# A change to a kernel

A Trainium2 kernel in Tile. Each change is traced through the code before it is run; then its result is given, and at the end why.

## The inputs

From the reference program:

~~~python
D_MODEL = 1024
BATCH = 1
SEQ = 1024
DEPTH = 1
GRID_W = 64
CTX_LEN = 256
N_HEADS = 8
HEAD_DIM = 64
ATTN_W = N_HEADS * HEAD_DIM
WIN_ROWS_MAX = 8
WIN_COLS = 16
FOURIER_GROUPS = 4
FOURIER_GROUP_DIM = 64
FOURIER_W = FOURIER_GROUPS * FOURIER_GROUP_DIM
CONV_W = 256
CONV_K = 31
N_BRANCHES = 3
NORM_EPS = 1e-6
IN_SIZES = (ATTN_W,) * 4 + (FOURIER_W,) * 2 + (CONV_W,) * 3 + (D_MODEL,) * N_BRANCHES
IN_W = sum(IN_SIZES)
kernel_name = 'hybrid_natten_fourier_conformer_prefix_block'
_drawn_inputs = setup_inputs
def setup_inputs(seed: int = 0) -> dict:
    key = jax.random.key(seed)
    ks = jax.random.split(key, 20)
    def nrm(k, shape, s):
        return jax.random.normal(k, shape, jnp.float32) * s
    return {
        'x': nrm(ks[0], (BATCH, SEQ, D_MODEL), 1.0),
        'c': nrm(ks[1], (BATCH, D_MODEL), 1.0),
        'ctx': nrm(ks[2], (BATCH, CTX_LEN, D_MODEL), 1.0),
        'c_ctx': nrm(ks[3], (D_MODEL,), 1.0),
        'w_mod': nrm(ks[4], (DEPTH, D_MODEL, 3 * D_MODEL), 0.5 * D_MODEL ** -0.5),
        'b_mod': nrm(ks[5], (DEPTH, 3 * D_MODEL), 0.01),
        'g_pre': 1.0 + nrm(ks[6], (DEPTH, D_MODEL), 0.02),
        'g_post': 1.0 + nrm(ks[7], (DEPTH, D_MODEL), 0.02),
        'w_in': nrm(ks[8], (DEPTH, D_MODEL, IN_W), D_MODEL ** -0.5),
        'rpb': nrm(ks[9], (DEPTH, N_HEADS, 2 * WIN_ROWS_MAX - 1, 2 * WIN_COLS - 1), 0.5),
        'w_four': nrm(ks[10], (DEPTH, FOURIER_W, FOURIER_W), FOURIER_W ** -0.5),
        'conv_dw': nrm(ks[11], (DEPTH, CONV_K, CONV_W), CONV_K ** -0.5),
        'conv_db': nrm(ks[12], (DEPTH, CONV_W), 0.01),
        'conv_ln_g': 1.0 + nrm(ks[13], (DEPTH, CONV_W), 0.02),
        'conv_ln_b': nrm(ks[14], (DEPTH, CONV_W), 0.01),
        'w_pw': nrm(ks[15], (DEPTH, CONV_W, CONV_W), CONV_W ** -0.5),
        'p_attn': nrm(ks[16], (DEPTH, ATTN_W, D_MODEL), ATTN_W ** -0.5),
        'p_four': nrm(ks[17], (DEPTH, FOURIER_W, D_MODEL), FOURIER_W ** -0.5),
        'p_conv': nrm(ks[18], (DEPTH, CONV_W, D_MODEL), CONV_W ** -0.5),
        'w_out': nrm(ks[19], (DEPTH, D_MODEL, D_MODEL), D_MODEL ** -0.5),
    }
def setup_inputs(seed=0):
    import zlib
    import numpy as np
    out = dict(_drawn_inputs(seed))
    spreads = {}
    factors = {'b_mod': 5.172,
     'g_pre': 6.523,
     'g_post': 25.982,
     'rpb': 5.323,
     'conv_db': 50.985,
     'conv_ln_g': 39.654,
     'conv_ln_b': 64.0}
    for name, (base, spread) in spreads.items():
        noise = np.random.default_rng([zlib.crc32(name.encode()), seed]).standard_normal(out[name].shape)
        drawn = base * np.exp(spread * noise) if base else spread * noise
        out[name] = jnp.asarray(drawn.astype(out[name].dtype))
    for name, factor in factors.items():
        out[name] = (out[name] * factor).astype(out[name].dtype)
    return out
~~~

## The kernel

This version passes the check below. Parts that the changes do not touch are left out, as marked.

~~~python
import math
from contextlib import ExitStack
import numpy as np
import concourse.bass as bass
import concourse.tile as tile
from concourse import mybir
from concourse._compat import with_exitstack
from concourse.masks import make_identity
F32 = mybir.dt.float32
F32R = mybir.dt.float32r
BF16 = mybir.dt.bfloat16
AF = mybir.ActivationFunctionType
ALU = mybir.AluOpType
PSUM = bass.MemoryType.PSUM
DRAM = bass.MemoryType.DRAM
P = 128
D = 1024
T = 1024
TC = 256
KT = D // P
EPS = 1e-6
OFF = 1.0e30
BIG = 3.0e38
GW = 64
ROWS = T // GW
CONV_K = 31
PADL = CONV_K // 2
RPB_R0 = 5
RPB_ROWS = 26
RPB_PITCH = 32
# ... lines 31 to 33 left out
COL_BSH, COL_BSC, COL_GPRE, COL_C, COL_DB, COL_LG, COL_LB, COL_DW = 0, 8, 16, 24, 40, 42, 44, 46
NCOL = COL_DW + 2 * CONV_K
def dap(ap, offset, dims):
    return bass.AP(tensor=ap.tensor, offset=ap.offset + offset, ap=dims)
def f32(ap):
    return ap.bitcast(F32)
@with_exitstack
def block_kernel(ctx: ExitStack, tc: tile.TileContext, x, ctxt, wmodp, wgate,
# ... lines 42 to 44 left out
    def after(later, earlier):
        tc.add_manual_dep(later.ins, earlier.ins.name,
                          mybir.DependencyInfo(mybir.DependencyClass.NoSync, mybir.DependencyReason.DATA),
                          reason="issue order")
    def pools(stack, **kw):
        return stack.enter_context(tc.tile_pool(reuse_waits="tile", **kw))
    dpool = ctx.enter_context(tc.tile_pool(name="dpool", bufs=1, space=DRAM))
    vd = dpool.tile([T + TC, D], F32, name="vd")
    fcd = dpool.tile([8, P, T], F32, name="fcd")
    thd = dpool.tile([16, P, T], F32, name="thd")
    wsd = dpool.tile([8, P, 1024], F32, name="wsd")
    cst = ctx.enter_context(tc.tile_pool(name="cst", bufs=1))
    wp = ctx.enter_context(tc.tile_pool(name="wp", bufs=2))
    hstack = ctx.enter_context(ExitStack())
    hp = pools(hstack, name="hp", bufs=1)
    colt = cst.tile([P, NCOL], F32, name="colt")
    sp.dma_start(colt, cols)
    ident = cst.tile([P, P], F32, name="ident")
    make_identity(nc, ident)
    mhalf = cst.tile([P, 1], F32, name="mhalf")
    pool.memset(mhalf, -0.5)
    ones = cst.tile([P, P], F32, name="ones")
    pool.memset(ones, 1.0)
    hb = cst.tile([P, 4], F32, name="hb")
    dve.tensor_scalar(out=hb, in0=colt[:, COL_LG:COL_LG + 4], scalar1=0.5, scalar2=None, op0=ALU.mult)
    hh = [hp.tile([P, T], F32R, tag=f"hh{k}", name=f"hh{k}") for k in range(KT)]
    hl = [hp.tile([P, T], F32R, tag=f"hl{k}", name=f"hl{k}") for k in range(KT)]
    def split(src, hi, lo, lo_eng=None):
        return act.copy(hi, src), (lo_eng or pool).tensor_tensor(out=lo, in0=src, in1=f32(hi), op=ALU.subtract)
    wq = []
    held = []
    state = {"raw": 0, "spl": 0, "grain": 2}
    def wreq(ap, k, n, parts=1, lo=None):
        wq.append([ap, k, n, None, None, None, parts, lo])
        return len(wq) - 1
    def emit_raw(i):
        while state["raw"] <= min(i, len(wq) - 1):
            e = wq[state["raw"]]
            t = wp.tile([P, e[1], e[2]], F32, tag="raw", bufs=2, name=f"raw{state['raw']}")
            sp.dma_start(t, e[0])
            e[3] = t
            state["raw"] += 1
    def emit_split(i):
        while state["spl"] <= min(i, len(wq) - 1):
# ... lines 89 to 94 left out
            e[4] = wp.tile([P, e[1], e[2]], F32R, tag="whi", name=f"whi{j}")
            e[5] = wp.tile([P, e[1], e[2]], F32R, tag="wlo", name=f"wlo{j}")
# ... lines 97 to 103 left out
    def wget(i):
        emit_split(i)
        emit_raw(i + 1)
        emit_split(i + 1)
        emit_raw(i + 2)
        return wq[i][4], wq[i][5]
    def wcol(c0, parts=1):
        return wreq(w_in[:, c0:c0 + P].rearrange("(k p) c -> p k c", p=P), KT, P, parts)
    def mm3(ps, wh, wl, mh, ml, start, stop, **kw):
        pe.matmul(ps, wh, mh, start=start, stop=False, **kw)
        pe.matmul(ps, wh, ml, start=False, stop=False, **kw)
        pe.matmul(ps, wl, mh, start=False, stop=stop, **kw)
    def tokens_half(pm, wh, wl, half):
        ps = pm.tile([P, 512], F32, tag="m", name="ps")
        s = slice(half * 512, half * 512 + 512)
        for k in range(KT):
            mm3(ps, wh[:, k], wl[:, k], hh[k][:, s], hl[k][:, s], k == 0, k == KT - 1)
            if (k + 1) % state["grain"] == 0 and k < KT - 1:
                yield None
        yield ps
    def run(gen):
        ps = None
        for v in gen:
            if v is not None:
                ps = v
        return ps
    def wv(ch, kk):
        return wreq(w_in[kk * 512:(kk + 1) * 512, V0 + ch * 256:V0 + ch * 256 + 256]
                    .rearrange("(k p) c -> p k c", p=P), 4, 256, 2, [pool, pool if (ch, kk) == (1, 1) else dve])
    def wdft(m, ch):
        return wreq(m[:, ch * 256:(ch + 1) * 256].rearrange("(k p) c -> p k c", p=P), 4, 256, 2, None)
# ... lines 135 to 152 left out
    i_p = [0] * 8
    plan = [["s0", "q1"], ["k2", "q2"], ["k3", "q3"], ["g2", "g3"]]
    for what in sum(plan, []) + ["s1"]:
        n = int(what[1])
# ... lines 157 to 181 left out
    H = (slice(0, 512), slice(512, 1024))
    def wide(tag, name):
        return wp.tile([P, KT, P], F32, tag=tag, name=name).rearrange("p k c -> p (k c)")
    sct = p0.tile([P, KT, 32], F32, name="sct")
    pool.memset(sct, 0.0)
    cth2 = p0.tile([P, 2 * KT], F32, name="cth2")
# ... lines 188 to 192 left out
    sel = p0.tile([P, 2], F32, name="sel")
# ... lines 194 to 200 left out
    mods = [cst.tile([P, 2, KT], F32, name=f"mods{v}") for v in range(2)]
    sv, av, svc, avc = mods[0][:, 0], mods[0][:, 1], mods[1][:, 0], mods[1][:, 1]
    def mod_load(a):
        for kk in range(KT // 2):
            t = wts[a, kk] = pz.tile([P, D], F32, tag="wmod", name="wt", bufs=8)
            sp.dma_start(t, wmodp[(a * KT // 2 + kk) * P:(a * KT // 2 + kk + 1) * P, :])
    def mod_rows(a):
        mps[a] = (ps0.tile([P, 512], F32, tag="c2_1", name="mps", bufs=1) if a < 2 else
                  pst0.tile([P, 512], F32, tag="tp", name="mps"))
        for k in range(KT):
            j = 32 * (k % 4)
            pe.matmul(mps[a][j:j + 32], sct[:, k], wts[a, k // 2][:, k % 2 * 512:k % 2 * 512 + 512],
                      start=k < 4, stop=k >= 4)
        r = mrow[a] = p0.tile([P, 512], F32, tag="mrow", name="mrow", bufs=1)
        act.copy(r, mps[a])
    def mod_cols(a):
        r = mrow[a]
        ps = pst0.tile([P, 4, 2], F32, tag="tp", name="mc")
        for q in range(4):
            pe.matmul(ps[:, q], r[:, q * P:(q + 1) * P], sel, start=True, stop=True)
        ks = slice(2 * a, 2 * a + 2)
        for v in range(2):
            dve.tensor_tensor(out=mods[v][:, :, ks], in0=ps.rearrange("p (s q) v -> p s q v", s=2)[:, :, :, v],
                              in1=colt[:, 0:2 * KT].rearrange("p (s k) -> p s k", s=2)[:, :, ks], op=ALU.add)
            dve.tensor_tensor(out=mods[v][:, 1, ks], in0=mods[v][:, 1, ks],
                              in1=colt[:, COL_GPRE + 2 * a:COL_GPRE + 2 * a + 2], op=ALU.mult)
    def norm_load(src, i, pl):
        xt = pl.tile([P, D], F32, tag=f"x{i}", name=f"x{i}")
        sp.dma_start(xt, src[i * P:(i + 1) * P, :])
        return xt
    def norm_scale(xt, pl, jp, jtag, eng=None):
        jk = jp.tile([P, D], F32, tag=jtag, name="sq", bufs=1)
        ms = pl.tile([P, 1], F32, tag="ms", name="ms", bufs=3)
# ... lines 234 to 236 left out
        else:
            ss = pl.tile([P, 1], F32, tag="ss", name="ss", bufs=3)
            act.activation(jk, xt, AF.Square, accum_out=ss)
            dve.tensor_scalar(out=ms, in0=ss, scalar1=1.0 / D, scalar2=EPS, op0=ALU.mult, op1=ALU.add)
        rs = pl.tile([P, 1], F32, tag="rs", name="rs", bufs=3)
# ... lines 242 to 246 left out
    def w0_load(k):
        w0[k] = [pz.tile([P, 384], F32, tag="w0r", name="wr", bufs=4)]
        sp.dma_start(w0[k][0], w_in[k * P:(k + 1) * P, CA0:CA0 + 384])
    def w0_split(k, lo=None):
        w0[k] += [pz.tile([P, 384], F32R, tag=f"w0{x}", name=f"w0{x}", bufs=4) for x in "hl"]
        split(*w0[k], lo)
    xT = {}
    def turn_bank(k, h):
        tag = {2: "c0_1", 3: "c1_1", 4: "c0_0", 5: "c1_0", 6: "c0_1", 7: "c1_1"}.get(k) if h == 0 else None
        return (ps0.tile([P, 512], F32, tag=tag, name="tp", bufs=1) if tag else
                pst0.tile([P, 512], F32, tag="tp", name="tp"))
    def turn_out(k, tp, eng):
        xT[k, 0] = p0.tile([P, 512], F32, name=f"xT{k}")
        if eng is act:
            act.copy(xT[k, 0], tp)
        else:
            dve.tensor_copy(xT[k, 0], tp)
    def turn(k, h, eng=None):
        tp = turn_bank(k, h)
        for i in range(4):
            pe.transpose(tp[:, i * P:(i + 1) * P], xts[h * 4 + i][:, k * P:(k + 1) * P], ident)
        if h == 0:
            turn_out(k, tp, eng)
        else:
            xT[k, h] = tp
            h_part(k, h)
    def h_part(k, h):
        src, t = xT[k, h], pz.tile([P, 512], F32, tag="h32", name="h32", bufs=3)
        act.activation(hh[k][:, H[h]], src, AF.Identity, scale=av[:, k:k + 1], bias=sv[:, k:k + 1])
        dve.tensor_scalar(out=t, in0=src, scalar1=av[:, k:k + 1], scalar2=sv[:, k:k + 1], op0=ALU.mult, op1=ALU.add)
        dve.tensor_tensor(out=hl[k][:, H[h]], in0=t, in1=f32(hh[k][:, H[h]]), op=ALU.subtract)
    def c_part(k, h):
        _, wh, wl = w0[k]
        if k == 0:
            for c in range(3):
                c_ps[c][h] = ps0.tile([P, 512], F32, tag=f"c{c}_{h}", name=f"c{c}_{h}", bufs=1)
# ... lines 283 to 290 left out
    def scales(i, eng=None):
        return norm_scale(xts[i], p0, p0 if eng is None else pz, "sq" if eng is None else "junk", eng)
# ... lines 293 to 388 left out
    UE, UW = 529, 1060
    u = [cv.tile([P, UW], F32, tag=f"u{c}", name=f"u{c}") for c in range(2)]
    cacc = [cva.tile([P, T + 2], F32, name=f"cacc{c}") for c in range(2)]
# ... lines 392 to 395 left out
    def glu(c, h, ca, cb):
        th = gt.tile([P, 512], F32, tag="gth", name="th")
        act.activation(th, cb, AF.Tanh, scale=0.5)
        dst = u[c].rearrange("p (r x) -> p r x", r=2)[:, :, 7 + 256 * h:263 + 256 * h]
        th, ca = (v.rearrange("p (x r) -> p r x", r=2) for v in (th, ca))
        dve.scalar_tensor_tensor(out=dst, in0=th, scalar=1.0, in1=ca, op0=ALU.add, op1=ALU.mult)
    dwt = colt[:, COL_DW:COL_DW + 2 * CONV_K]
    dve.tensor_scalar(out=dwt, in0=dwt, scalar1=0.5, scalar2=None, op0=ALU.mult)
    def wk(c, k):
        return dwt[:, c * CONV_K + k:c * CONV_K + k + 1]
    wsum2 = cv.tile([P, 2, 16], F32, name="wsum2")
# ... lines 407 to 410 left out
    cb_ = cv.tile([P, 512], F32, tag="cb_", name="cb_")
    def fir(acc, src, ws, n, first=None):
        for k, w in enumerate(ws):
            v = src[:, k:k + n]
            if k > 0:
                tc.keep_in_program_order(dve.scalar_tensor_tensor(
                    out=acc, in0=v, scalar=w, in1=acc, op0=ALU.mult, op1=ALU.add))
            elif first is None:
                dve.tensor_scalar(out=acc, in0=v, scalar1=w, scalar2=None, op0=ALU.mult)
            else:
                dve.scalar_tensor_tensor(out=acc, in0=v, scalar=w, in1=first, op0=ALU.mult, op1=ALU.subtract)
            yield
# ... lines 423 to 426 left out
        yield from fir(pa, ue, [wk(c, k) for k in range(0, CONV_K, 2)], 513)
        yield from fir(cb_, uo, [wk(c, k) for k in range(1, CONV_K, 2)], 512)
# ... lines 429 to 437 left out
    ca1 = [cv.tile([P, 512], F32, tag=f"ca1{h}", name=f"ca1{h}") for h in range(2)]
# ... lines 439 to 441 left out
    def conv_all():
        for c in range(2):
            yield from conv_gen(c)
    conv = conv_all()
    def taps(n):
        for _ in range(n):
            next(conv, None)
# ... lines 449 to 452 left out
    kctx = [kcp.tile([P, 2, TC], F32R, name=f"kctx{p}") for p in range(4)]
    bx = ExitStack()
    hcp = pools(bx, name="hcp", bufs=1)
    ch_ = [hcp.tile([P, TC], F32R, name=f"ch{k}") for k in range(KT)]
    cl_ = [hcp.tile([P, TC], F32R, name=f"cl{k}") for k in range(KT)]
    yf = [hcp.tile([P, T], F32, name=f"yf{m}") for m in range(2)]
    fa = pools(bx, name="fa", bufs=1)
    uts = [fa.tile([P, T], F32, tag=f"fold{c}", name=f"ut{c}") for c in range(2)]
# ... lines 461 to 465 left out
    def defer(n, f):
        if now[0] is None:
            f()
        else:
            later.append((now[0] + n, f))
    def put_k(dst, ps, s):
        for h_, (a, b) in enumerate(((0, 64), (64, 0))):
            act.activation(dst[a:a + 64, h_, s], ps[a:a + 64], AF.Copy, scale=-0.125)
            def low(h_=h_, a=a, b=b):
                dve.scalar_tensor_tensor(out=dst[b:b + 64, h_, s], in0=ps[a:a + 64], scalar=-0.125,
                                         in1=f32(dst[a:a + 64, h_, s]), op0=ALU.mult, op1=ALU.subtract)
            defer(1 + h_, low)
    def gate_tile(wi, pmx, tmp, pre, post):
        wh, wl = wget(wi)
        for h in range(2):
# ... lines 481 to 483 left out
            th = tmp.tile([P, 512], F32, tag="gth", name="th")
            act.activation(th, ps, AF.Tanh, scale=0.5)
            s = slice(h * 512, h * 512 + 512)
            def gate(th=th, ps=ps, s=s):
                dve.scalar_tensor_tensor(out=th, in0=th, scalar=1.0, in1=ps, op0=ALU.add, op1=ALU.mult)
                pool.tensor_tensor(out=post(s), in0=pre(s), in1=th, op=ALU.mult)
            defer(1, gate)
            yield
    def col_tile(wi, use):
        wh, wl = wget(wi)
        for h in range(2):
            for v in tokens_half(pm, wh, wl, h):
                if v is not None:
                    use(h, v)
                yield
    vcount = []
    def vtag():
        vcount.append(0)
        i = len(vcount) % 4
        return {"tag": "vs", "bufs": 2} if i < 2 else {"tag": ("e32", "o32")[i - 2], "bufs": 1}
    def value_part(ch, wi, tiles):
        wh, wl = wget(i_v[ch][wi])
        for t in range(10):
# ... lines 507 to 515 left out
            if wi == 1 and t % 2 == 1:
                for i in range(2):
                    vs = hb2["p"].tile([P, 2, 4, 64], F32R, **vtag(), name="vs")
# ... lines 519 to 523 left out
    def context_keys(p):
        wh, wl = wget(i_kc[p])
        ps = pm.tile([P, 256], F32, tag="m", name="ps")
        for k in range(KT):
            mm3(ps, wh[:, k], wl[:, k], ch_[k], cl_[k], k == 0, k == KT - 1)
            if k == 3:
                yield
        put_k(kctx[p], ps, slice(0, TC))
        yield
    def dft_part(ch, i, eo):
        wh, wl = wget(i_dft[ch][i])
        eo.append(pm.tile([P, 2, 256], F32, tag="m", name="eo"))
# ... lines 536 to 542 left out
        for m in range(2):
            pse, pso = eo[0][:, m], eo[1][:, m]
            es = b2.tile([P, 256], F32, tag="es", name="es")
# ... lines 546 to 554 left out
    def put_th(row):
        def use(h, v):
            th = gt.tile([P, 512], F32, tag="gth", name="th")
            act.activation(th, v, AF.Tanh, scale=0.5)
            sp.dma_start(thd[row][:, h * 512:h * 512 + 512], th)
        return use
    hb2 = {}
    def main_b():
# ... lines 563 to 565 left out
        for what in border:
            n = int(what[1])
            if what[0] == "v":
                if what[2] == "0":
                    tiles = [pm.tile([P, 2, 256], F32, tag="m", name="ps") for _ in range(5)]
# ... lines 571 to 583 left out
    def adv(n):
        for _ in range(n):
            next(main, None)
            tap["acc"] += tap["rate"]
            while tap["acc"] >= 1.0:
                tap["acc"] -= 1.0
                taps(1)
# ... lines 591 to 593 left out
    def ln_tile(what, i, dt=F32):
        return ln["p"].tile([P, 512], dt, tag=f"{what}{i % 2}", name=what)
    def pair_sum(i, v0, v1):
        t, hi, lo = ln_tile("oh", i), ln_tile("eh", i, F32R), ln_tile("el", i, F32R)
        dve.tensor_tensor(out=t, in0=v0, in1=v1, op=ALU.add)
        split(t, hi, lo, dve)
        return hi, lo
    def channel_norm():
        omat = ln["p"].tile([P, P], F32R, tag="h_bc", name="omat")
        act.activation(omat, ones, AF.Copy, scale=1.0 / 256.0)
        vs8 = cva.tile([P, 8], F32, name="vs8")
        rs8 = cva.tile([P, 8], F32, name="rs8")
# ... lines 606 to 610 left out
        for h, s in enumerate(halves):
            mean = pm.tile([P, 512], F32, tag="m", name="mean")
# ... lines 613 to 622 left out
        for h in range(2):
            pv_ = pm.tile([P, 4, 2], F32, tag="m", name="pv_")
# ... lines 625 to 637 left out
        for h, s in enumerate(halves):
            rsb.append(pm.tile([P, 512], F32, tag="m", name="rsb"))
            pe.matmul(rsb[h], ones, dgs[h], start=True, stop=True)
            zz.append([])
            for c in range(2):
# ... lines 643 to 650 left out
                zz[h].append([(cv if t[0] == "c" else ln["p"]).tile([P, 512], F32R, tag=t, name="zz") for t in p_])
# ... lines 652 to 654 left out
        yc = [cv.tile([P, UW], F32, tag=f"u{m}", name=f"yc{m}")[:, 0:T] for m in range(2)]
        for h in range(2):
            for m in range(2):
                ms = slice(m * P, (m + 1) * P)
                ps = pm.tile([P, 512], F32, tag="m", name="ps")
# ... lines 660 to 679 left out
    for k in range(KT):
        adv(1)
        tp = pt_.tile([P, 256], F32, tag="t", name="tp")
        for i in range(2):
            pe.transpose(tp[:, i * P:(i + 1) * P], cts[i][:, k * P:(k + 1) * P], ident)
        h32 = cz.tile([P, 256], F32, tag="h32", name="h32")
# ... lines 686 to 693 left out
    def half_load(src, shape, tag, bp, b2, rtag=None):
        r = b2.tile(shape, F32, tag=rtag or f"cr{tag}", name=f"r_{tag}", bufs=2 if rtag else 1)
        sp.dma_start(r, src)
        hi = bp.tile(shape, F32R, tag=f"h_{tag}", name=f"h_{tag}")
        lo = bp.tile(shape, F32R, tag=f"l_{tag}", name=f"l_{tag}")
        split(r, hi, lo)
        return hi, lo
# ... lines 701 to 703 left out
    ef, of, alt = [], [], []
    def fold(c):
        ut = uts[c]
        e32 = b2.tile([P, 512], F32, tag="e32", name="e32", bufs=1)
        o32 = b2.tile([P, 512], F32, tag="o32", name="o32", bufs=1)
# ... lines 709 to 713 left out
        eh, el = bp.tile([P, 512], F32R, tag=f"eh{c}", name=f"eh{c}"), bp.tile([P, 512], F32R, tag=f"el{c}", name=f"el{c}")
        oh, ol = bp.tile([P, 512], F32R, tag=f"oh{c}", name=f"oh{c}"), bp.tile([P, 512], F32R, tag=f"ol{c}", name=f"ol{c}")
# ... lines 716 to 719 left out
    def fold_alt(c):
        ut = uts[c]
        df = b2.tile([P, 512], F32, tag="e32", name="df", bufs=1)
        a32 = b2.tile([P, 2], F32, tag="a32", name="a32")
        pool.tensor_copy(a32[:, 0:1], ut[:, 512:513])
        dve.tensor_tensor(out=df, in0=ut[:, 0:T:2], in1=ut[:, 1:T:2], op=ALU.subtract)
        dve.tensor_reduce(out=a32[:, 1:2], in_=df, axis=mybir.AxisListType.X, op=ALU.add)
        ah, al = bp.tile([P, 2], F32R, name=f"ah{c}"), bp.tile([P, 2], F32R, name=f"al{c}")
        split(a32, ah, al)
        alt.append((ah, al))
# ... lines 730 to 736 left out
    for si, (bh_, bl_) in enumerate(((bch, bcl), (bsh, bsl))):
        for k in range(2):
            ps = pt_.tile([P, 256], F32, tag="t", name="ps")
            mm3(ps, bh_, bl_, wfh[:, k], wfl[:, k], True, True)
            hi = fa.tile([P, 256], F32R, name=f"wch{si}{k}")
            lo = fa.tile([P, 256], F32R, name=f"wcl{si}{k}")
# ... lines 743 to 747 left out
    for si, (f, nm) in enumerate(((ef, "a"), (of, "b"))):
        fh = fa.tile([P, 4, 256], F32R, tag="fold0" if si else "foldbh", name=f"{nm}h")
        fl = fa.tile([P, 4, 256], F32R, tag="fold1" if si else "foldbl", name=f"{nm}l")
        for n in range(4):
            ps = pt_.tile([P, 256], F32, tag="t", name="ps")
# ... lines 753 to 762 left out
    for m in range(2):
        ps = pt_.tile([P, 2], F32, tag="t", name="ps")
# ... lines 765 to 767 left out
        ed = bp.tile([P, 3], F32, name=f"ed{m}")
# ... lines 769 to 789 left out
    WJ = (24, 32, 32, 24)
    CJ = (0, 8, 24, 40)
    MJ = (0, 1, 1, 2)
    mk = a1.tile([P, 6, 384], BF16, name="mk")
    pool.dma_start(mk, masks)
    raws = {}
    def bias_base(p, a, h_, ty):
        t = a1.tile([P, 12, 32], F32, tag=f"braw{h_}{ty}", name="braw")
        off = (2 * p + h_) * RPB_ROWS * RPB_PITCH + (RPB_R0 - 4 * a) * RPB_PITCH - 8 * ty
        sp.dma_start(t.rearrange("p a b -> p (a b)"),
                     dap(rpbp, off, [[RPB_PITCH, 8], [1, 16], [1, 384]]))
        raws[h_, ty] = t
# ... lines 802 to 805 left out
    def k_tile(p):
        kst = a1.tile([P, 2, T], F32R, tag="kst", name="kst", bufs=2)
        wh, wl = wget(i_k[p])
        for h in range(2):
            for v in tokens_half(pm, wh, wl, h):
                if v is not None:
                    put_k(kst, v, slice(h * 512, h * 512 + 512))
                yield
        kv[p] = [kst, [], None]
    def q_tile(p):
        wh, wl = wget(i_q[p])
        for h in range(2):
            qd = a1.tile([P, 2, 2, 4, P], F32R, tag="qd", name="qd", bufs=3)
# ... lines 819 to 823 left out
                def dst(q0, hl_, h_, qd=qd):
                    return qd[q0:q0 + 64, hl_, h_, :, ::-1].rearrange("p j (r c) -> p j r c", r=8)
                def high(h_, src=src, dst=dst):
                    act.copy(dst(64 * h_, 0, h_), src[h_])
                def low(h_, src=src, dst=dst, qd=qd):
                    a, b = 64 * h_, 64 - 64 * h_
                    dve.tensor_tensor(out=dst(a, 1, h_), in0=src[h_], in1=f32(dst(a, 0, h_)), op=ALU.subtract)
                    sp.dma_start(f32(qd[b:b + 64, :, h_]), f32(qd[a:a + 64, :, h_]))
# ... lines 832 to 837 left out
        vc = a1.tile([P, 2, 256], F32R, tag="vc", name="vc", bufs=2)
        sp.dma_start(f32(vc), vd[T:T + TC, p * 256:(p + 1) * 256].rearrange("(b p) e -> p b e", p=P))
        kv[p][2] = vc
    def main_l():
        yield from k_tile(0)
        yield from q_tile(0)
        yield from k_tile(1)
# ... lines 845 to 848 left out
    scf = psc.tile([P, 3, 512], F32, name="scb").rearrange("p a b -> p (a b)")
    ao_stack = ExitStack()
    aop = pools(ao_stack, name="aop", bufs=1, side="right")
    attn = [aop.tile([P, T], F32, tag="attn", name="attn0", bufs=2)]
    ag = pools(ats, name="ag", bufs=2)
    a2 = pools(ats, name="a2", bufs=2)
    def s_tile(d):
        wh, wl = wget(i_s[d][2])
        for h in range(2):
            for v in tokens_half(pm, wh, wl, h):
                if v is not None:
                    th = ag.tile([P, 512], F32, tag="gth", name="th")
                    act.activation(th, v, AF.Tanh, scale=0.5)
                    sp.dma_start(thd[d][:, h * 512:h * 512 + 512], th)
                yield
    th3 = []
    def ga_tile(p):
        if p == 3:
            wh, wl = wget(i_ga[p])
            for h in range(2):
# ... lines 869 to 871 left out
                th = a2.tile([P, 512], F32, tag="th3", name="th3")
# ... lines 873 to 880 left out
    FILL = {"k": k_tile, "q": q_tile, "s": s_tile, "g": ga_tile}
    live = {}
    biases = [a2.tile([P, 640], F32, name=f"bias{h_}", bufs=1) for h_ in range(2)]
# ... lines 884 to 886 left out
    FULL = (lambda n: slice(384 - n, 640), lambda n: slice(0, TC + n))
    WIN = (lambda n: 0, lambda n: TC)
    CTX = (lambda n: n, lambda n: 0)
    def bias_add(p, a, j, h_):
        W = WJ[j]
        n = 12 * W
        dst = biases[h_][:, WB0[h_](n)].rearrange("p (r w) -> p r w", w=W)
        pool.tensor_tensor(out=dst, in0=mk[:, a * 3 + MJ[j], 0:n].rearrange("p (r w) -> p r w", w=W),
                           in1=raws[h_, min(j, 1)][:, :, 0:W], op=ALU.subtract)
        if j % 3 == 0 and (p, a) != (3, 1):
            bias_base(p + a, 1 - a, h_, j // 3)
    def scores(p, a, j, h_):
        kst, qds, vc = kv[p]
        W, C = WJ[j], CJ[j]
        n = 12 * W
        r0 = 4 * a
        if h_ == 0:
            vt = a2.tile([P, 3, 256], F32R, tag="vt", name="vt", bufs=3)
# ... lines 905 to 918 left out
    def exps(p, a, j, h_):
        n = 12 * WJ[j]
        pr = a2.tile([P, n + TC], F32, tag="pr", name="pr", bufs=3)
        mn = a2.tile([P, 1], F32, tag="mn", name="mn", bufs=3)
        sc = scf[:, 512 - n:512 + TC] if h_ == 0 else scf[:, 512 + TC:1024 + n]
        dve.tensor_tensor_reduce(out=pr, in0=sc, in1=biases[h_][:, FULL[h_](n)], scale=1.0, scalar=BIG,
                                 op0=ALU.add, op1=ALU.min, accum_out=mn)
        live["pr", p, a, j, h_] = pr, mn
    def expo(p, a, j, h_):
        pr, mn = live["pr", p, a, j, h_]
        sums = a2.tile([P, 1], F32, tag="sums", name="sums", bufs=3)
        act.activation(pr, pr, AF.Exp, scale=-1.0, bias=mn, accum_out=sums)
        live["pr", p, a, j, h_] = pr, sums
    def norm(p, a, j, h_):
        pr, sums = live["pr", p, a, j, h_]
        rc = a2.tile([P, 1], F32, tag="rc", name="rc", bufs=3)
        dve.reciprocal(rc, sums)
        dve.tensor_scalar(out=pr, in0=pr, scalar1=rc, scalar2=None, op0=ALU.mult)
    def bands(j):
        return ((P, 0, 5),) if WJ[j] == 32 else ((4 * WJ[j], 0, 3), (P, 3, 5))
    def turn(p, a, j, h_):
        n, kw = 12 * WJ[j], 4 * WJ[j]
        pr, _ = live.pop(("pr", p, a, j, h_))
        tp = ppt.tile([P, 8, P], F32, tag="tp", name="tp")
        for b in range(5):
            w0, c0 = WIN[h_](n), CTX[h_](n)
            src = pr[:, w0 + b * kw:w0 + (b + 1) * kw] if b < 3 else pr[:, c0 + (b - 3) * P:c0 + (b - 2) * P]
            pe.transpose(tp[0:(kw if b < 3 else P), b], src, ident)
        live["tp", p, a, j, h_] = tp
    def turn_hi(p, a, j, h_):
        tp = live.pop(("tp", p, a, j, h_))
        pt = a2.tile([P, 5, 2, P], F32R, tag="pt", name="pt")
        for q, b0, b1 in bands(j):
            act.copy(pt[0:q, b0:b1, 0], tp[0:q, b0:b1])
        live["pt", p, a, j, h_] = pt, tp
    def turn_lo(p, a, j, h_):
        pt, tp = live["pt", p, a, j, h_]
        for q, b0, b1 in bands(j):
            dve.tensor_tensor(out=pt[0:q, b0:b1, 1], in0=tp[0:q, b0:b1], in1=f32(pt[0:q, b0:b1, 0]),
                              op=ALU.subtract)
    def weighted(p, a, j, h_):
        vc = kv[p][2]
        kw = 4 * WJ[j]
        vt, (pt, _) = live["vt", p, a, j], live.pop(("pt", p, a, j, h_))
        if h_ == 0:
            live["pv"] = ppv.tile([P, 2, 2, P], F32, tag="pv", name="pv")
        o = live["pv"][:, h_].rearrange("p a b -> p (a b)")
        for b in range(5):
            vv = vt[0:kw, b, h_ * P:(h_ + 1) * P] if b < 3 else vc[:, b - 3, h_ * P:(h_ + 1) * P]
            mv = pt[0:(kw if b < 3 else P), b].rearrange("p a b -> p (a b)")
            pe.matmul(o, vv, mv, start=(b == 0), stop=(b == 4))
        live["o", p, a, j, h_] = o
    def swap(p, a, j, h_):
        if h_ == 0:
            live["t"] = (a2.tile([P, 256], F32, tag="pvs", name="s_"), a2.tile([P, 256], F32, tag="pvt", name="t_"))
        lo_, hi_ = ((64, 0), (0, 64))[h_]
        act.copy(live["t"][0][hi_:hi_ + 64], live["o", p, a, j, h_][lo_:lo_ + 64])
    def join(p, a, j, h_):
        s_, t_ = live["t"]
        o = live.pop(("o", p, a, j, h_))
        hi_ = (0, 64)[h_]
        dve.tensor_tensor(out=t_[hi_:hi_ + 64], in0=o[hi_:hi_ + 64], in1=s_[hi_:hi_ + 64], op=ALU.add)
        if h_ == 0:
            return
        dst = attn[p].rearrange("p (r c) -> p r c", c=GW)[:, 8 * a:8 * a + 8, 16 * j:16 * j + 16]
        pool.tensor_tensor(out=dst, in0=t_[:, 0:P][:, ::-1].rearrange("p (r c) -> p r c", c=16),
                           in1=t_[:, P:2 * P][:, ::-1].rearrange("p (r c) -> p r c", c=16), op=ALU.add)
# ... lines 986 to 988 left out
    def fill_pair(p):
        for what in plan[p]:
            yield from FILL[what[0]](int(what[1]))
    units = [(p, a, j, h_) for p in range(4) for a in range(2) for j in range(4) for h_ in range(2)]
    NU = len(units)
# ... lines 994 to 997 left out
    for i in range(NU + 4):
        n = i % 16
        if n == 0:
            for _ in cur:
                pass
            if i < NU:
                cur, left = fill_pair(i // 16), 16 * len(plan[i // 16])
                if i > 0:
                    attn.append(aop.tile([P, T], F32, tag="attn", name=f"attn{i // 16}", bufs=2))
# ... lines 1007 to 1011 left out
        def at(lag, f):
            if 0 <= i - lag < NU:
                f(*units[i - lag])
# ... lines 1015 to 1044 left out
    mgt = [mp.tile([P, 4, T], F32, name=f"mg{i}") for i in range(2)]
# ... lines 1046 to 1050 left out
    d2 = pools(d2s, name="d2", bufs=5)
    def tmp(name):
        return d2.tile([P, 512], F32, tag="tmp", name=name)
    def slot(i, name):
        return gp.tile([P, T], F32R, tag=f"g{i}", name=name)
# ... lines 1056 to 1062 left out
    MG = (6, 5, 4, 7, 3, 2, 1, 0)
    ts = {}
    def parts(k):
        return [[f32(v) for v in bop[i][k]] for i in ((1, 1), 1, (2, 1), (2, 2))]
    def h_sums(k):
        (b11, l11), (b12, l12), _, (b22, l22) = parts(k)
        for n in (1, 2, 3, 0):
            i = 4 * k + (n - 1) % 4
            ts[n, k] = mg[MG[i // 2]][:, H[i % 2]]
        t0, t1, t2, t3 = (ts[n, k] for n in range(4))
        dve.tensor_tensor(out=t0, in0=b12, in1=l12, op=ALU.add)
        dve.tensor_tensor(out=t2, in0=b22, in1=l22, op=ALU.add)
        dve.tensor_tensor(out=t1, in0=t0, in1=b11, op=ALU.subtract)
        dve.tensor_tensor(out=t1, in0=t1, in1=l11, op=ALU.subtract)
        dve.tensor_tensor(out=t3, in0=t2, in1=t0, op=ALU.subtract)
        dve.tensor_tensor(out=t2, in0=t2, in1=t1, op=ALU.subtract)
    def h_last(k):
        b21, l21 = parts(k)[2]
        t2 = ts[4, k] = ts[2, k]
        dve.tensor_tensor(out=t2, in0=b21, in1=t2, op=ALU.subtract)
        dve.tensor_tensor(out=t2, in0=t2, in1=l21, op=ALU.add)
    def h_split(n, *ks):
        for k in ks:
            split(ts[n, k], *bop[n][k], dve)
    ops = {}
    NP = len(pairs)
    def wtile(nm):
        return [wp.tile([P, KT, P], F32R, tag=t, name=nm) for t in ("whi", "wlo")]
    def put(n, name, src, hl_, j):
        dst = [v[:, 4 * j:4 * j + 4] for v in hl_]
        split(src, *dst, dve)
        ops[n, name] = dst
    def blocks(n):
        if n >= NP:
            c0, c1 = ((n - NP + 4 * i) * P for i in range(2))
            return (mgt[0][:, :, c0:c0 + P], mgt[1][:, :, c0:c0 + P],
                    mgt[0][:, :, c1:c1 + P], mgt[1][:, :, c1:c1 + P])
        r0, r1 = (wq[i][3] for i in pairs[n][2])
        return r0[:, 0:4], r0[:, 4:8], r1[:, 0:4], r1[:, 4:8]
    def prep_a(n):
        if n < NP:
            emit_raw(pairs[n][2][1])
        a11, a12, _, _ = blocks(n)
        c0 = wtile(f"c0{n}")
        put(n, "a11", a11, c0, 0)
        put(n, "a12", a12, c0, 1)
    def wsum(n, i):
        a11, a12, a21, a22 = blocks(n)
        i0, i1, op = ((a21, a22, ALU.add), (ops.get((n, 0)), a11, ALU.subtract), (a11, a21, ALU.subtract),
                      (a12, ops.get((n, 1)), ALU.subtract))[i]
        t = swp.tile([P, 512], F32, tag="sw", name=f"w{i}")
        t = t.rearrange("p (k c) -> p k c", k=4)
        dve.tensor_tensor(out=t, in0=i0, in1=i1, op=op)
        ops[n, i] = t
    def prep_b(n, which=(0, 1)):
        if (n, "c1") not in ops:
            ops[n, "c1"] = [slot(12 + i, f"c1{n}").rearrange("p (k c) -> p k c", k=8) for i in range(2)]
        for i in which:
            put(n, f"s{i + 1}", ops[n, i], ops[n, "c1"], i)
    def prep_c(n, which=(0, 1)):
        if (n, "c2") not in ops:
            ops[n, "c2"] = wtile(f"c2{n}")
        for i in which:
            put(n, f"s{3 + i}", ops[n, 2 + i], ops[n, "c2"], i)
    def prep_d(n):
        c3 = (slot(15 if n == 1 else 14, f"c3{n}") if n < NP else hp.tile([P, T], F32R, tag="hh7", name=f"c3{n}"))
        c3 = c3.rearrange("p (k c) -> p k c", k=8)
        c3 = c3[:, 0:4], c3[:, 4:8]
        put(n, "a22", blocks(n)[3], c3, 0)
    def raws(n):
        emit_raw(pairs[n - 1][2][1] + 2)
    def product(ps, n, a, b, start):
        ah, al = ops[n, a]
        for k in range(4):
            mm3(ps, ah[:, k], al[:, k], *(bop if n < NP else wop)[b][k], start and k == 0, k == 3, skip_group_check=True)
    def bank(name):
        return pm.tile([P, 512], F32, tag="m", name=name)
    def snap(n, ps, eng, name):
        t = tmp(name) if n < NP else d3.tile([P, 512], F32, name=name, **(dict(tag="tmp", bufs=2) if name == "s5" else dict(tag="c")))
        if eng is act:
            act.copy(t, ps)
        else:
            dve.tensor_copy(t, ps)
        return t
    def emit_th(row, h, src):
        th = d2.tile([P, 512], F32, tag="th", name="th", bufs=2)
        act.activation(th, src, AF.Tanh, scale=0.5)
        sp.dma_start(row[:, H[h]], th)
    def emit_gate(n, i, h, src):
        if n >= NP:
            pend.append((n, i, h, src))
            return
        kind, d, _ = pairs[n]
        s = H[h]
        if kind == "a":
            act.activation(mg[d + i][:, s], src, AF.Tanh, scale=0.5)
        elif kind == "s":
            emit_th(thd[d + i], h, src)
        else:
            th = d2.tile([P, 512], F32, tag="th", name="th", bufs=2)
            act.activation(th, src, AF.Tanh, scale=0.5)
            dve.scalar_tensor_tensor(out=th, in0=th, scalar=1.0, in1=src, op0=ALU.add, op1=ALU.mult)
            pool.tensor_tensor(out=mg[d + i][:, s], in0=mg[d + i][:, s], in1=th, op=ALU.mult)
            sp.dma_start(fcd[d + i][:, s], mg[d + i][:, s])
    def add(eng, a, b):
        eng.tensor_tensor(out=a, in0=a, in1=b, op=ALU.add)
        return a
    px = {}
    pend = []
    def step(n, what):
        if what == "p1":
            px[n, "x"] = bank("x")
            product(px[n, "x"], n, "a11", (1, 1), True)
            px[n, "s1"] = snap(n, px[n, "x"], act, "s1")
        elif what == "p2":
            px[n, "y"] = bank("y")
            product(px[n, "y"], n, "a12", (2, 1), True)
        elif what == "g2":
            emit_gate(n, 0, 0, add(dve, px[n, "s1"], px[n, "y"]))
        elif what == "p5":
            px[n, "z"] = bank("z")
            product(px[n, "z"], n, "s1", 1, True)
            if n > 0:
                px[n, "s5"] = snap(n, px[n, "z"], act, "s5")
        elif what == "p6":
            product(px[n, "x"], n, "s2", 2, False)
            px[n, "s2"] = snap(n, px[n, "x"], dve, "u2")
        elif what == "p7":
            product(px[n, "x"], n, "s3", 3, False)
            px[n, "u3"] = snap(n, px[n, "x"], dve, "u3")
        elif what == "g7":
            if n == 0:
                px[n, "s5"] = snap(n, px[n, "z"], act, "s5")
            emit_gate(n, 1, 1, add(dve, *(px[n, v] for v in (("s5", "u3") if n < NP else ("u3", "s5")))))
        elif what == "p3":
            if n == 0:
                px[n, "v"] = bank("v")
                product(px[n, "v"], n, "s4", (2, 2), True)
            else:
                product(px[n, "z"], n, "s4", (2, 2), False)
        elif what == "g3":
            t = add(dve, px[n, "s2"], px[n, "z"])
            if n == 0:
                t = add(dve, t, px[n, "v"])
            emit_gate(n, 0, 1, t)
        elif what == "p4":
            if n < NP:
                px[n, "w"] = bank("w")
                product(px[n, "w"], n, "a22", 4, True)
            else:
                product(px[n, "x"], n, "a22", 4, False)
                emit_gate(n, 1, 0, px[n, "x"])
        elif what == "g4":
            emit_gate(n, 1, 0, add(dve, px[n, "u3"], px[n, "w"]))
    allman = ExitStack()
    allman.enter_context(tc.manual_schedule(engines={
        mybir.EngineType.PE, mybir.EngineType.Activation, mybir.EngineType.DVE, mybir.EngineType.Pool,
        mybir.EngineType.SP}))
    def reg(i, h):
        emit_th(thd[12 + i], h, run(tokens_half(pm, *wf[i], h)))
    state["lo"] = dve
    emit_split(i_f[0])
    h_sums(0)
    h_sums(1)
    wf = [wget(w) for w in i_f]
    del state["lo"]
    reg(0, 1)
    h_sums(2)
    reg(0, 0)
    prep_a(0)
    h_sums(3)
    reg(1, 1)
    for i in (0, 1, 3, 2):
        wsum(0, i)
    h_split(2, 0, 1)
    reg(1, 0)
    prep_c(0, (1,))
    prep_d(0)
    raws(1)
    order = [8, 9, 10, 11, 14, 15, 0, 1, 2, 3, 12, 13, 4, 5, 6, 7]
    gh, gl = [], []
    def stack_load():
        for k in range(8):
            for t, s in zip((hh, hl), H):
                sp.dma_start(f32(t[k][:, H[0]]), fcd[k][:, s])
    def stack_in(*ks):
        for k in ks:
            gh.append(slot(order[2 * k], f"gh{k}"))
            gl.append(slot(order[2 * k + 1], f"gl{k}"))
        for t, s in zip((hh, hl), H):
            for k in ks:
                split(f32(t[k][:, H[0]]), gh[k][:, s], gl[k][:, s], dve)
    def go(n, *what):
        for w in what:
            step(n, w)
    go(0, "p1", "p2")
    h_split(2, 2, 3)
    prep_b(0, (1,))
    go(0, "p3")
    prep_a(1)
    h_split(1, 0, 1, 2, 3)
    prep_b(0, (0,))
    prep_c(0, (0,))
    go(1, "p1", "p2")
    go(0, "g2")
    h_split(3, 0, 1)
    go(0, "p6")
    h_split(3, 2, 3)
    wsum(1, 0)
    wsum(1, 1)
    go(0, "p5")
    prep_b(1, (1, 0))
    go(0, "p7")
    wsum(1, 2)
    wsum(1, 3)
    prep_d(1)
    raws(2)
    go(1, "p6", "g2")
    prep_c(1)
    prep_a(2)
    h_last(0)
    go(1, "p5")
    wsum(2, 0)
    wsum(2, 1)
    h_last(1)
    go(0, "g3")
    go(1, "p7")
    prep_b(2, (1, 0))
    go(0, "g7")
    go(1, "p3")
    h_split(4, 0, 1)
    go(2, "p1", "p2")
    go(1, "g3")
    h_last(2)
    h_last(3)
    go(1, "g7")
    h_split(4, 2, 3)
    for r in (6, 7, 4, 5, 0, 1):
        sp.dma_start(mg[r], fcd[r])
    go(2, "p6", "g2")
    wsum(2, 2)
    wsum(2, 3)
    go(2, "p5")
    prep_c(2)
    go(0, "p4")
    prep_d(2)
    raws(3)
    go(0, "g4")
    go(1, "p4", "g4")
    go(2, "p7")
    prep_a(3)
    go(2, "p4", "g7", "g4")
    for i in range(4):
        wsum(3, i)
    prep_d(3)
    prep_b(3)
    raws(4)
    go(2, "p3", "g3")
    prep_c(3)
    for n in range(3, NP):
        more = n + 1 < NP
        go(n, "p1", "p2", "g2")
        if more:
            prep_a(n + 1)
            wsum(n + 1, 0)
            wsum(n + 1, 1)
        else:
            stack_load()
        go(n, "p4")
        if more:
            prep_d(n + 1)
        else:
            stack_in(0, 1, 2)
        go(n, "p6")
        if more:
            wsum(n + 1, 2)
            wsum(n + 1, 3)
            raws(n + 2)
        else:
            stack_in(3)
            state["lo"] = dve
            emit_split(i_p[0])
        go(n, "p5")
        if more:
            prep_b(n + 1)
        else:
            stack_in(4)
        go(n, "p7", "g7", "g4")
        if not more:
            stack_in(5)
        go(n, "p3", "g3")
        if more:
            prep_c(n + 1)
    stack_in(6, 7)
    hslot = [f"h{c}{k}" for k in range(KT) for c in "hl"]
    def hw(i, name):
        return hp.tile([P, T], F32, tag=hslot[i], name=name)
    wr = {}
    def load_blocks(j):
        for b in range(4):
            wr[b, j] = hw(2 * b + j, f"wr{b}{j}")
            r0 = (b // 2) * 512 + j * 256
            sp.dma_start(wr[b, j].rearrange("p (k c) -> p k c", k=2),
                         w_out[r0:r0 + 256, (b % 2) * 512:(b % 2) * 512 + 512].rearrange("(k p) c -> p k c", p=P))
    def wt(n, j, eng):
        i0, i1 = ((1, 0), (3, 4), (3, 1), (2, 5))[n]
        wr[4 + n, j] = wr[1, j] if n == 2 else hw((8, 10, None, 6)[n] + j, f"wt{n}{j}")
        eng.tensor_tensor(out=wr[4 + n, j], in0=wr[i0, j], in1=wr[i1, j], op=ALU.subtract)
    def wstore(n):
        for j in range(2):
            sp.dma_start(wsd[2 * n + j], wr[4 + n, j])
    WB = (0, 2, 4, 5, 6, 3, 7)
    WK = ((1, 1), (2, 1), 1, 2, 3, (2, 2), 4)
    WD = ((2, 3), (6, 7), (0, 1), (10, 11), (4, 5), (12, 13), (8, 9),
          (4, 5), (6, 7), (0, 1), (2, 3), (8, 9), (10, 11), (14, 15))
    WL = {8: 8, 9: 9, 10: 10, 11: 11, 12: 14}
    wop = {k: [None] * 4 for k in WK}
    wld = {}
    def wload(i):
        b, j = WB[i // 2], i % 2
        r0 = (b // 2) * 512 + j * 256
        t = wld[i] = (gp.tile([P, T], F32, tag=f"g{WL[i]}", name=f"wl{i}") if i in WL else
                      wp.tile([P, T], F32, tag="raw", name=f"wl{i}", bufs=2))
        sp.dma_start(t.rearrange("p (k c) -> p k c", k=2),
                     w_out[r0:r0 + 256, (b % 2) * 512:(b % 2) * 512 + 512].rearrange("(k p) c -> p k c", p=P)
                     if b < 4 else wsd[2 * (b - 4) + j].rearrange("p (k c) -> p k c", k=2))
    def wsplit(i, lo=None):
        b, j = WB[i // 2], i % 2
        v = [hp.tile([P, T], F32R, tag=hslot[t], name=f"wo{i}") if i < 7 else slot(t, f"wo{i}") for t in WD[i]]
        split(wld[i] if i in wld else wr[b, j], *v, lo or dve)
        for k in range(2):
            wop[WK[i // 2]][2 * j + k] = tuple(t[:, H[k]] for t in v)
    csil = cst.tile([P, KT], F32, name="csil")
    cth = cst.tile([P, KT], F32, name="cth")
    gacc = hw(14, "gacc")
    gate = {}
    gws, grow = {}, []
    def gw_load(k):
        if k < 8:
            t = gws[k] = hw((12, 13, 15)[k % 3], "gw")
            sp.dma_start(t, wgate[k * P:(k + 1) * P, :])
    def gate_rows(k):
        if k == 0:
            act.activation(cth, colt[:, COL_C:COL_C + KT], AF.Tanh, scale=0.5)
            dve.scalar_tensor_tensor(out=csil, in0=cth, scalar=1.0, in1=colt[:, COL_C:COL_C + KT],
                                     op0=ALU.add, op1=ALU.mult)
            dve.tensor_scalar(out=gacc, in0=gws[0], scalar1=csil[:, 0:1], scalar2=None, op0=ALU.mult)
        else:
            dve.scalar_tensor_tensor(out=gacc, in0=gws[k], scalar=csil[:, k:k + 1], in1=gacc,
                                     op0=ALU.mult, op1=ALU.add)
            if k > 0:
                gw_load(k + 2)
    def grow_load():
        for i in range(2):
            grow.append(hw(12 + i, "grow"))
            sp.dma_start(grow[i], dap(rows2, i * D, [[0, P], [1, D]]))
    def gate_end():
        ggb = gate["ggb"] = hw(15, "ggb")
        for s in H:
            ps = bank("ps")
            pe.matmul(ps, ones, gacc[:, s], start=True, stop=True)
            dve.scalar_tensor_tensor(out=ggb[:, s], in0=ps, scalar=0.5, in1=grow[0][:, s], op0=ALU.mult, op1=ALU.add)
            pool.tensor_tensor(out=ggb[:, s], in0=ggb[:, s], in1=grow[1][:, s], op=ALU.mult)
    thq = {}
    def th_load(d):
        for h in range(2):
            for b in (1, 2):
                t = thq[d, b, h] = tmp("th") if b == 1 else swp.tile([P, 512], F32, tag="sw", name="th")
                sp.dma_start(t, thd[d + 8 * (b == 1)][:, H[h]])
# ... lines 1432 to 1446 left out
    def side(d, h):
# ... lines 1448 to 1476 left out
        if (d, h) == (7, 0):
            wload(7)
            c0 = wtile("c0o")
            put(NP, "a11", mgt[0][:, :, 0:P], c0, 0)
            put(NP, "a12", mgt[1][:, :, 0:P], c0, 1)
            wsum(NP, 2)
        for i in WS.get((d, h), ()):
            wsplit(i)
    WS = {(4, 0): (0,), (4, 1): (1,), (5, 0): (2,), (5, 1): (3,), (6, 0): (4,), (6, 1): (5,), (7, 0): (6,)}
# ... lines 1486 to 1492 left out
    ssum = cst.tile([P, 16], F32, name="ssum")
    yrow, vrow = {}, {}
    def flush():
        while pend:
            emit_out(*pend.pop(0))
    xts = {}
    def x_load(n):
        for i in range(2):
            t = xts[n, i] = wp.tile([P, D], F32, tag="raw", name="xt", bufs=2)
            r = (n - NP + 4 * i) * P
            sp.dma_start(t, x[r:r + P, :])
    def emit_out(n, i, h, src):
        t = n - NP + 4 * i
        ggb = gate["ggb"]
        first = (t, 1 - h) not in yrow
        ss = ssum[:, 2 * t + h:2 * t + h + 1]
        sq = d3.tile([P, 512], F32, tag="tmp", name="sq", bufs=2)
        act.activation(sq, src, AF.Square, accum_out=ss)
        if first:
            v = vrow[t] = d3.tile([P, 1], F32, tag="v", name="v", bufs=4)
# ... lines 1513 to 1517 left out
        if (i, h) == (1, 0):
            y = yrow[t, h] = d3.tile([P, 512], F32, tag="c", name="y")
            dve.tensor_tensor(out=y, in0=src, in1=ggb[:, H[h]], op=ALU.mult)
        elif (n, i, h) == (NP + 3, 0, 1):
            y = yrow[t, h] = swp.tile([P, 512], F32, tag="sw", name="y")
# ... lines 1523 to 1530 left out
        rs = d3.tile([P, 1], F32, tag="rs", name="rs", bufs=2)
        pool.tensor_tensor(out=rs, in0=v, in1=mhalf, op=ALU.pow)
        xt = xts[n, i]
        for s, y in ((H[v], yrow[t, v]) for v in (1 - h, h)):
            dve.scalar_tensor_tensor(out=xt[:, s], in0=y, scalar=rs, in1=xt[:, s], op0=ALU.mult, op1=ALU.add)
            sp.dma_start(out[t * P:(t + 1) * P, s], xt[:, s])
    n = NP
    wsum(n, 0)
    go(n, "p1")
    prep_b(n, (0,))
    wsum(n, 1)
    wsplit(7)
    prep_b(n, (1,))
    go(n, "p2", "g2")
    wsplit(8)
    go(n, "p5")
# ... lines 1547 to 1560 left out
    prep_a(n + 1)
    go(n, "p3", "g3")
    wsum(n + 1, 2)
    prep_b(n + 1)
    wsum(n + 1, 3)
    flush()
    go(n, "g7")
    go(n, "p4")
    prep_c(n + 1)
    go(n + 1, "p1")
    prep_d(n + 1)
    for n in range(NP + 1, NP + 4):
        more = n + 1 < NP + 4
        go(n, "p2", "p6", "g2")
        flush()
        x_load(n)
        if more:
            prep_a(n + 1)
            wsum(n + 1, 0)
# ... lines 1580 to 1582 left out
        flush()
        if more:
            prep_b(n + 1)
            wsum(n + 1, 2)
            wsum(n + 1, 3)
        go(n, "g7")
        if more:
            go(n, "p3", "g3")
            prep_c(n + 1)
        else:
            flush()
            go(n, "p3", "g3")
        flush()
        go(n, "p4")
        if more:
            prep_d(n + 1)
            go(n + 1, "p1")
        else:
            flush()
# ... lines 1602 to 1605 left out
def _masks():
    m = np.full((P, 6, 384), OFF, np.float32)
    for a in range(2):
        for jt, (j, W, C) in enumerate(((0, 24, 0), (1, 32, 8), (3, 24, 40))):
            v = m[:, a * 3 + jt, :12 * W].reshape(8, 16, 12, W)
            for r in range(8):
                rs = min(max(8 * a + r - 4, 0), ROWS - 8) - 4 * a
                for c in range(16):
                    cs = min(max(16 * j + c - 8, 0), GW - 16) - C
                    v[7 - r, 15 - c, rs:rs + 8, cs:cs + 16] = 0.0
    return m
def _constants():
    n = np.arange(512)
    ph = 2.0 * np.pi * ((n[:, None] * n[None, :]) % 1024) / 1024.0
    d = np.arange(64)
    pd = 2.0 * np.pi * ((d[:, None] * d[None, :]) % 64) / 64.0
    bc, bs = np.zeros((P, P)), np.zeros((P, P))
    for i in range(2):
        s = slice(64 * i, 64 * i + 64)
        bc[s, s], bs[s, s] = np.cos(pd) / 256.0, np.sin(pd) / 256.0
    return [a.astype(np.float32) for a in (bc, bs, np.cos(ph), np.sin(ph))]
def kernel(**inputs):
# ... lines 1628 to 1630 left out
    def col(v, n):
        return v.reshape(n, P).T
# ... lines 1633 to 1651 left out
    for name, a in arrays.items():
        a = np.ascontiguousarray(a)
        feed[f"in_{name}_dram"] = a
        aps.append(nc.dram_tensor(f"in_{name}_dram", a.shape, mybir.dt.from_np(a.dtype), kind="ExternalInput").ap())
    o = nc.dram_tensor("out_0_dram", (T, D), F32, kind="ExternalOutput").ap()
# ... lines 1657 to 1661 left out
~~~

## The check

Each version is built for the chip and then run in the instruction-level simulator with its race detector on. The run must end, and the outputs must be finite and agree with the reference within bounds. A version can fail by a data race, a semaphore race, a deadlock, NaN or inf, wrong values, a read of memory that it has not written, or a refusal by the build. The simulator fills memory that was never written with NaN and refuses most reads of bytes that still belong to an earlier tile. Tile gives a tile its slot at its first write; tiles of one tag take their slots in the order in which the code first writes them, while other ready work may be reordered; a deadlock over slots is found when the kernel is built.

## Change 1, to the kernel above

~~~diff
--- before.py
+++ after.py
@@ -1186,7 +1186,7 @@
                 px[n, "s5"] = snap(n, px[n, "z"], act, "s5")
         elif what == "p6":
             product(px[n, "x"], n, "s2", 2, False)
-            px[n, "s2"] = snap(n, px[n, "x"], dve, "u2")
+            px[n, "s2"] = snap(n, px[n, "x"], dve if n < NP else act, "u2")
         elif what == "p7":
             product(px[n, "x"], n, "s3", 3, False)
             px[n, "u3"] = snap(n, px[n, "x"], dve, "u3")
@@ -1266,6 +1266,7 @@
     go(1, "p1", "p2")
     go(0, "g2")
     h_split(3, 0, 1)
+    h_last(0)
     go(0, "p6")
     h_split(3, 2, 3)
     wsum(1, 0)
@@ -1278,25 +1279,24 @@
     prep_d(1)
     raws(2)
     go(1, "p6", "g2")
+    h_last(1)
     prep_c(1)
     prep_a(2)
-    h_last(0)
     go(1, "p5")
     wsum(2, 0)
     wsum(2, 1)
-    h_last(1)
     go(0, "g3")
+    h_last(2)
     go(1, "p7")
     prep_b(2, (1, 0))
-    go(0, "g7")
     go(1, "p3")
-    h_split(4, 0, 1)
     go(2, "p1", "p2")
     go(1, "g3")
-    h_last(2)
+    h_split(4, 0, 1)
     h_last(3)
+    go(0, "g7")
+    h_split(4, 2, 3)
     go(1, "g7")
-    h_split(4, 2, 3)
     for r in (6, 7, 4, 5, 0, 1):
         sp.dma_start(mg[r], fcd[r])
     go(2, "p6", "g2")
@@ -1317,11 +1317,13 @@
     prep_d(3)
     prep_b(3)
     raws(4)
-    go(2, "p3", "g3")
+    go(2, "p3")
+    go(3, "p1")
+    go(2, "g3")
     prep_c(3)
     for n in range(3, NP):
         more = n + 1 < NP
-        go(n, "p1", "p2", "g2")
+        go(n, "p2", "g2")
         if more:
             prep_a(n + 1)
             wsum(n + 1, 0)
@@ -1350,7 +1352,10 @@
         go(n, "p7", "g7", "g4")
         if not more:
             stack_in(5)
-        go(n, "p3", "g3")
+        go(n, "p3")
+        if more:
+            go(n + 1, "p1")
+        go(n, "g3")
         if more:
             prep_c(n + 1)
     stack_in(6, 7)
~~~

### Trace

1. Hunks in the diff's order.
 - `p6`: for n >= NP the snap of bank x into the `d3` tag "c" tile moves from DVE to ACT.
 - `h_last(0)` moves up before `go(0, "p6")`. `h_last(1)` moves before `prep_c(1)`, and `h_last(2)` before `go(1, "p7")`. These touch the ts halves inside `mg`.
 - `go(0, "g7")` moves down past pair 2's p1 and p2 and past g3 of pair 1. It touches bank z0 and a `tmp` slot.
 - `h_split(4, 0, 1)` moves after `go(1, "g3")`, and `h_split(4, 2, 3)` before `go(1, "g7")`.
 - `go(2, "p3", "g3")` becomes `go(2, "p3")`, `go(3, "p1")`, `go(2, "g2")`.
 - The loop drops "p1" from its head. Its tail becomes p3, then p1 of n+1 if `more`, then g3.

2. ACT snap. `act.copy(t, ps)` reads fp32 PSUM and writes fp32 SBUF. The Trainium skill lets ScalarE read PSUM at any dtype, so the operand is legal. The tile, its tag and its place in the traced order are the same, and Tile derives the waits. The step closes.

3. Are the moved `h_last` calls early? `h_last(k)` overwrites `ts[2, k]` in place, which `h_split(2, k)` must read first. `h_split(2, 0, 1)` is traced before the first `go`, and `h_split(2, 2, 3)` right after `go(0, "p1", "p2")`. The earliest moved call, `h_last(0)`, comes after `go(0, "g2")`, so both are ahead of it. Its other reads, `parts(k)[2]`, are bop (2,1), written before the phase. `h_split(4, 0, 1)` follows `h_last(0)` and `h_last(1)`. `h_split(4, 2, 3)` follows `h_last(2)` and `h_last(3)`. The first consumer of bop 4 is `go(0, "p4")`, later still. The mg loads that overwrite the ts halves follow all of the splits. Each reader still has its writer ahead of it.

4. Does late `go(0, "g7")` exhaust the five `tmp` slots?
 - After p7 of pair 0 and g2 of pair 1, s1 of pairs 0 and 1 is gone. u2(0) and u3(0) live.
 - p6 and p5 of pair 1 add u2(1) and s5(1): four. g3 of pair 0 frees u2(0): three.
 - p7 of pair 1 adds u3(1): four. p1 of pair 2 adds s1(2): five.
 - g3 of pair 1 ends u2(1): four. g7 of pair 0 then writes s5(0): five, in the slot just freed by earlier instructions.
 Five suffice. For the banks, z0, z1, x2 and y2 are live together, four. The earlier x0, y0, v0, x1, y1 already needed five. No cycle appears here.

5. Loop tail. With n=3 and `more`, `prep_a(4)` is traced before p4 of pair 3, so `ops[4, "a11"]` exists when `go(4, "p1")` runs at the tail. The live `tmp` tiles are then u2(3) and s1(4), since s5 and u3 end at g7 and g4. A middle trip is alike. On the last trip, n = NP-1, `more` is false and no p1 is issued; pair NP has its own `go(n, "p1")` later. Every n from 4 to NP-1 gets p1 once, at the previous tail, and n=3 gets it from the line before the loop. `px[n, "x"]` and `px[n, "s1"]` are therefore set when the head runs p2 and g2. This part is sound.

6. The lines before the loop are now `go(2, "p3")`, `go(3, "p1")`, `go(2, "g2")`. Is "g2" a second call? Listing pair 2's steps after the change: p1, p2; then `go(2, "p6", "g2")`; p5; p7; p4, g7, g4; p3; and "g2" again. So g2 runs twice. The removed line held the only g3 for pair 2, because the loop starts at n=3. g3 of pair 2 is never issued.

7. What does the second g2 compute? `emit_gate(n, 0, 0, add(dve, px[n, "s1"], px[n, "y"]))` adds in place. The first call leaves s1 + y in the s1 tile. The second makes it s1 + 2y. The target is again tile i=0, half h=0, so a gate that was right is recomputed from a wrong sum.

8. Could the second g2 meet a reused slot or bank? Tile releases a tile after all of its accessors, so s1(2) and y2 stay allocated until the second call. `tmp` count: u3(0), u3(1), s1(2), u2(2), s5(2) makes five at p5, with u2(2) having no reader left. g4 of pairs 0 and 1 free two before u3(2). At `go(3, "p1")` only s1(2) and s1(3) live. The banks then include y2, z2 and x3, with w0, w1, w2 ended by their g4. The buffer count of `pm` is on a left-out line, but the live number is below the five already needed. No deadlock or stale read follows from the printed lines.

9. What does the missing g3 leave behind? g3 is `emit_gate(n, 0, 1, t)`, the only writer of tile d+0, half 1, for pair 2. The kind and d come from `pairs`, on left-out lines.
 - Gate kind (`else`): `mg[d][:, H[1]]` and `fcd[d][:, H[1]]` keep the ungated branch. Half 0 is multiplied by a gate twice, the second one wrong. All of it is finite and enters the products through `stack_load`.
 - Kind "a": half 1 of `mg[d]` holds older finite data in place of the tanh.
 - Kind "s": half 1 of a `thd` row has no writer here, and `th_load` would read DRAM never written, giving NaN.
 The loads `for r in (6, 7, 4, 5, 0, 1): sp.dma_start(mg[r], fcd[r])` stand directly before the first `go(2, "p6", "g2")`. The gate kind is the one that needs `mg` loaded, which suggests that pair 2 is of that kind with finite data, though it does not prove it.

10. Is the error small enough to hide? 512 tokens of a 128-wide channel tile lack their gate, and the other 512 carry a squared-like gate. Every output channel contracts over that tile, so the difference is of ordinary size, far beyond rounding.

11. Weighing. The moved h_last, h_split, g7 and p1 steps hold up. The certain fault, on every schedule, is pair 2 losing g3 and running g2 twice. Waits are derived by Tile, so no race is expected. The forecast is finite wrong values, with a NaN from an unwritten `thd` half as the alternative if pair 2 should be of kind "s".

Verdict before the run: it gives wrong values (chance of passing: 2 in 100).

### Result

The version passed the check. It also gave the right result on a Trainium2 chip.

## Why change 1 passed

A near version deadlocked:

~~~text
DeadlockException: Deadlock detected!
Tile s5_6133 (needed by I-6134, InstTensorCopy from kernel.py::1143) is waiting for a slot of tag 'tmp' of pool 'd2' (bufs=5); all of that tag's slots are held by s1_6114, s5_6056, u2_6023, u3_5998, u3_6081.
If the tiles on a line above must be live at the same time, raise bufs= for their tag or give some of them another tag.
  line 1662, in kernel: with tile.TileContext(nc) as tc:
~~~

From that version to this one:

~~~diff
--- before.py
+++ after.py
@@ -1292,8 +1292,8 @@
     go(1, "p3")
     go(2, "p1", "p2")
+    go(1, "g3")
     h_split(4, 0, 1)
+    h_last(3)
     go(0, "g7")
-    h_last(3)
-    go(1, "g3")
     h_split(4, 2, 3)
     go(1, "g7")
~~~

The tightest place is tag "tmp" of pool `d2`, with `bufs=5`. After `go(2, "p1", "p2")` the live tiles are u3 of pair 0, u2, s5 and u3 of pair 1, and s1 of pair 2: five. `go(0, "g7")` then takes a new tile, because for n == 0 it runs `snap(n, px[n, "z"], act, "s5")`. The line that makes room is `go(1, "g3")`, now ahead of it: it is the last user of pair 1's u2. Four remain, and s5 of pair 0 is the fifth. It falls to three at `go(1, "g7")`, and in the later steps of the pairs it never passes four.

The near version had `go(0, "g7")` first. Its message lists s1_6114, s5_6056, u2_6023, u3_5998 and u3_6081 as holders while s5_6133 waits. The message prints no pair numbers, but its five names match the five counted above, where the only live u2 is pair 1's, because `go(0, "g3")` has already ended pair 0's. Its last reader stood behind the blocked step under `manual_schedule`, so the slot could never be freed.

The deciding rule comes from the message and `bufs=5`: tiles of one tag that are live together may not exceed its slots. The other moves keep writer before reader: for each k, `h_last` follows `h_split(2, ...)` and precedes `h_split(4, ...)`, and each pair gets p1 once.

The trace in hindsight. The misreading starts in the list of step 1, which gives the third added line as `go(2, "g2")`. Step 6 builds on it: it says "g2 runs twice" and that g3 of pair 2 is "never issued". It took the third added line for a second g2 without comparing it with the removed `go(2, "p3", "g3")`. The hunk only splits that call around `go(3, "p1")`, and the remainder is pair 2's g3. The loop tail has the same form, `go(n, "p3")`, p1 of n+1, `go(n, "g3")`, and a correct result on the chip excludes a lost half tile.

Steps 7, 9 and 10 fall with it, and so do the "certain fault" and the forecast of step 11. Step 8's counts are wrong as well: s1 of pair 2 ends at `go(2, "p6", "g2")`, u2 of pair 2 ends at g3, so p5 reaches four tiles, not five, and at `go(3, "p1")` the live pair is u2 of pair 2 and s1 of pair 3; bank y2 has ended at pair 2's g2 by then. Step 4 had already counted the real risk correctly, and step 5 holds.

To carry over. When a step list over one tag is reordered under `manual_schedule`, count the live tiles at each new allocation and, where every slot is taken, check that the last user of a held tile is traced before it. When one call is split into several, match every step name against the removed line before calling one lost or doubled.
